# A change to a kernel

A Trainium2 kernel in Tile. Each change is traced through the code before it is run; then its result is given, and at the end why.

## The inputs

From the reference program:

~~~python
D_MODEL = 1024
BATCH = 1
SEQ = 512
DEPTH = 1
GRID_W = 64
CTX_LEN = 256
DN_HEADS = 8
DN_HEAD_DIM = 128
DN_WIDTH = DN_HEADS * DN_HEAD_DIM
SHORT_CONV = 5
CHUNK = 64
POOL_GROUPS = 4
POOL_WINDOWS = (2, 4, 8, 16)
POOL_WIDTH = D_MODEL
POOL_GROUP_DIM = POOL_WIDTH // POOL_GROUPS
D_MIX = DN_WIDTH + POOL_WIDTH
PROJ_SIZES = (3 * DN_WIDTH, 4 * DN_HEADS, DN_WIDTH, POOL_WIDTH, POOL_WIDTH)
D_PROJ = sum(PROJ_SIZES)
PROJ_SPLITS = tuple(int(s) for s in np.cumsum(PROJ_SIZES)[:-1])
EPS = 1e-6
DEPTH_2 = 2
N_HEADS = 8
HEAD_DIM = 64
ATTN_WIDTH = N_HEADS * HEAD_DIM
CONV_CH = 512
CONV_K = 31
D_FF = 2816
D_PLE = 256
Q_BLOCK = 128
FFN_RES = 0.5
Q0 = 0
K0 = Q0 + ATTN_WIDTH
V0 = K0 + ATTN_WIDTH
F0 = V0 + ATTN_WIDTH
C0 = F0 + N_HEADS
GA0 = C0 + 2 * CONV_CH
GC0 = GA0 + D_MODEL
IN_COLS = GC0 + D_MODEL
_drawn_inputs = setup_inputs
def setup_inputs(seed=0):
    out = dict(first_inputs(seed))
    for name, value in second_inputs(seed + 1).items():
        if name != "x":
            out[name + "_2"] = value
    return out
def setup_inputs(seed=0):
    import zlib
    import numpy as np
    out = dict(_drawn_inputs(seed))
    spreads = {}
    factors = {'ctx': 3.077, 'c_ctx': 3.66, 'b_mod': 4.848, 'conv_b_2': 3.861, 'g_ple_2': 5.145}
    for name, (base, spread) in spreads.items():
        noise = np.random.default_rng([zlib.crc32(name.encode()), seed]).standard_normal(out[name].shape)
        drawn = base * np.exp(spread * noise) if base else spread * noise
        out[name] = __import__('jax').numpy.asarray(drawn.astype(out[name].dtype))
    for name, factor in factors.items():
        out[name] = (out[name] * factor).astype(out[name].dtype)
    return out
~~~

## The kernel

This version passes the check below. Parts that the changes do not touch are left out, as marked.

~~~python
import numpy as np
from contextlib import ExitStack
import concourse.bass as bass
import concourse.tile as tile
from concourse import mybir
F32 = mybir.dt.float32
F32R = mybir.dt.float32r
AF = mybir.ActivationFunctionType
ALU = mybir.AluOpType
PSUM = bass.MemoryType.PSUM
P = 128
S = 512
D = 1024
KD = D // P
# ... lines 15 to 17 left out
GRP = 8
UNIT = 4
# ... lines 20 to 72 left out
class Stream:
# ... lines 74 to 77 left out
        self.raw = {}
    def _load(self, u):
# ... lines 80 to 83 left out
        if g not in self.raw:
            self.raw = {g: self.pool.tile([P, GRP * P], F32, tag="wraw", name="wraw", bufs=3)}
# ... lines 86 to 91 left out
        hi = self.pool.tile([P, UNIT * P], F32R, tag="whi", name="whi", bufs=3)
        lo = self.pool.tile([P, UNIT * P], F32R, tag="wlo", name="wlo", bufs=3)
# ... lines 94 to 97 left out
    def get(self, key, n=1):
# ... lines 99 to 104 left out
        hi, lo = self.units[u]
# ... lines 106 to 112 left out
def make_consts(tc, kk, cpool):
    nc = tc.nc
    kk.ident = cpool.tile([P, P], F32, name="ident")
    nc.gpsimd.memset(kk.ident, 0.0)
    nc.gpsimd.affine_select(out=kk.ident, in_=kk.ident, compare_op=ALU.not_equal, fill=1.0, base=0,
                            pattern=[[-1, P]], channel_multiplier=1)
    kk.ones = {}
    for n in (1024, 512):
        t = cpool.tile([P, P], F32, name=f"ones{n}")
        nc.vector.memset(t, 1.0 / n)
        kk.ones[n] = t
    kk.epsb = cpool.tile([P, 1], F32, name="epsb")
    nc.vector.memset(kk.epsb, EPS)
    kk.identr = cpool.tile([P, P], F32R, name="identr")
    nc.vector.tensor_copy(kk.identr, kk.ident)
def mm3(nc, ps, w, x, start, stop):
    wh, wl = w
    xh, xl = x
    nc.tensor.matmul(ps, lhsT=wh, rhs=xh, start=start, stop=False)
    nc.tensor.matmul(ps, lhsT=wh, rhs=xl, start=False, stop=False)
    nc.tensor.matmul(ps, lhsT=wl, rhs=xh, start=False, stop=stop)
def split_scaled(nc, hi, lo, src, scale):
    nc.scalar.activation(hi, src, AF.Copy, scale=scale)
    nc.vector.scalar_tensor_tensor(lo, src, scale, hi.bitcast(F32), op0=ALU.mult, op1=ALU.subtract)
def split(nc, hi, lo, src):
    nc.scalar.copy(hi, src)
    nc.vector.tensor_tensor(lo, src, hi.bitcast(F32), op=ALU.subtract)
def par_col(par, po, name, l, m, j=0):
    o = po[name][0] + (l * po[name][1] + m) * po[name][2] + j
    return par[:, o:o + 1]
def block2(tc, kk, W, h, xp, x0, sq0, p_t, par, out_t):
    nc = tc.nc
    with ExitStack() as ctx:
        cp = ctx.enter_context(tc.tile_pool(name="b2c", bufs=1))
# ... lines 147 to 152 stand in the diff
        CV = ("gh8", "gl8", "gh9", "gl9", "gh10", "gl10", "cy0", "cy1")
        po = kk.paroff
        def pcol(name, l, m, j=0):
            return par_col(par, po, name, l, m, j)
        def tmp(name="t", shape=(P, S), dt=F32):
            return tp.tile(list(shape), dt, tag="t", name=name, bufs=NB)
        def psum(name):
            return acc.tile([P, S], F32, tag="acc", name=name)
        def paux(name, shape=(P, S)):
            return aux.tile(list(shape), F32, tag="aux", name=name)
        qk2 = [[[cp.tile([66, S], F32R, name=f"{n}2{b}{i}") for n in "qk"] for i in range(2)] for b in range(2)]
        ones2 = tmp("ones2")[64:66]
# ... lines 165 to 169 left out
        mt = tmp("mt", (P, P))
# ... lines 171 to 174 left out
        xh, xl = x0
        nx = [[None] * KD, [None] * KD]
        st = K()
        def mtile(i, name, dt=F32R):
            return mp.tile([P, S], dt, tag=f"m{i}", name=name)
        def prep(m, gname, l, alt=False):
            if alt:
                nx[0][m], nx[1][m] = mtile(2 * m, f"nh{m}"), mtile(2 * m + 1, f"nl{m}")
            else:
                nx[0][m] = xp.tile([P, S], F32R, tag=f"xh{m}", name=f"xh{m}")
# ... lines 185 to 189 left out
        def sumsq(m):
# ... lines 191 to 193 left out
            else:
                t = tmp("sqm")
                nc.scalar.activation(t, h[m], AF.Square)
                nc.vector.tensor_tensor(st.sq, st.sq, t, op=ALU.add)
        def rstd(dst, ps, rows=P):
            s = tmp("rs")[:, :dst.shape[-1]]
            nc.scalar.activation(s, ps, AF.Sqrt, bias=kk.epsb)
# ... lines 201 to 204 left out
        def norm(sq=None, n=1024):
            sq = st.sq if sq is None else sq
            ps = paux("ssps")
            nc.tensor.matmul(ps, lhsT=kk.ones[n], rhs=sq, start=True, stop=True)
            R = cp.tile([P, S], F32, tag="R", name="R", bufs=2)
            rstd(R, ps)
            return R
        def proj(name, l, col, ps=None, k_n=KD, x=None):
            ps = psum("pj") if ps is None else ps
            x = (xh, xl) if x is None else x
# ... lines 215 to 218 left out
        def proj_steps(ps, name, l, col):
            for k in range(KD):
                mm3(nc, ps, W.get((name, l, k * P, col)), (xh[k], xl[k]), k == 0, k == KD - 1)
                yield
        def token_sums(sq):
            ps = paux("ts", (P, 8))
            for t in range(4):
                nc.tensor.matmul(ps[:, 2 * t:2 * t + 2], lhsT=sq[:, t * P:t * P + P], rhs=kk.ones[1024][:, 0:2],
# ... lines 227 to 233 stand in the diff
            nc.vector.tensor_tensor(s, v, s, op=ALU.mult)
            nc.vector.scalar_tensor_tensor(r, s, 1.5, r, op0=ALU.add, op1=ALU.mult)
        def spread(r):
            ps = paux("spread")
            for t in range(4):
                nc.tensor.matmul(ps[:, t * P:t * P + P], lhsT=r[:, t:t + 1].to_broadcast([P, P]), rhs=kk.ident,
# ... lines 240 to 247 stand in the diff
            nc.vector.tensor_tensor(v[1], v[1], r[0], op=ALU.mult)
            nc.vector.tensor_tensor(v[1], v[1], r[0], op=ALU.mult)
            nc.vector.tensor_scalar(v[1], v[1], EPS, None, op0=ALU.add)
            token_rstd(r[1], v[1])
            nc.vector.tensor_tensor(r[1], r[1], r[0], op=ALU.mult)
            R = cp.tile([P, S], F32, tag="R", name="R", bufs=2)
            nc.scalar.copy(R, spread(r[1]))
            def scale_h():
                Rh = tmp("Rh")
                nc.scalar.copy(Rh, spread(r[0]))
                for m in range(KD):
                    nc.vector.tensor_tensor(h[m], h[m], Rh, op=ALU.mult)
            return R, scale_h
        def ffn(l, wi, wo, after, first=False):
            if first:
                R, scale_h = first_norm()
            else:
                R = norm()
            for half in range(2):
                gh, gl = [], []
                for jj in range(HALF):
# ... lines 269 to 271 left out
                    a = tmp("fa")
                    nc.vector.tensor_tensor(a, pa, R, op=ALU.mult)
                    nc.scalar.activation(a, a, AF.Silu)
                    b = tmp("fb")
                    nc.vector.tensor_tensor(b, pb, R, op=ALU.mult)
# ... lines 277 to 294 left out
        def mixer(l, after):
            R = norm()
# ... lines 297 to 338 left out
            def conv_steps():
                for cb in range(4):
# ... lines 341 to 344 left out
                    for j in range(29, -1, -1):
                        s = 30 - j
                        nc.vector.scalar_tensor_tensor(yy[:, s:], ca[cb][:, :S - s], pcol("conv_w", l, cb, j),
                                                       yy[:, s:], op0=ALU.mult, op1=ALU.add)
                        yield
                    y.append(yy)
# ... lines 351 to 359 left out
            def heads(hp, qk1, filler):
                rr = [slice(64 * i, 64 * i + 64) for i in range(2)]
                def fill(n):
                    for _ in range(n):
                        next(filler, None)
                pp = [[], []]
                for qb in range(4):
# ... lines 367 to 373 left out
                        nc.tensor.matmul(ps[:, :n], lhsT=q[:, qs], rhs=k[:, :n], start=False, stop=False)
                    fill(FILL[qb])
# ... lines 376 to 382 stand in the diff
                        nc.vector.reciprocal(sm[:, 2:3], sm[:, 1:2])
                        if ENG2["pe"] == "a":
                            nc.scalar.activation(pe, pe, AF.Copy, scale=sm[:, 2:3])
                        else:
                            nc.vector.tensor_scalar(pe, pe, sm[:, 2:3], None, op0=ALU.mult)
                        pp[i].append(pe)
                    taps(TAPS1[qb])
                po_ = paux("o")
                for kb in range(4):
                    n = S - kb * P
                    pts = []
                    for i in range(2):
                        ps = paux("pt")
                        for qb in range(kb, 4):
                            nc.tensor.transpose(ps[:, (qb - kb) * P:(qb - kb) * P + P], pp[i][qb][:, kb * P:kb * P + P],
                                                kk.ident)
                        t = mtile(8 + kb % 2 * 4 + 2 * i, "pt", F32)[:, :n]
                        copy = nc.scalar.copy if ENG2["pt"][i] == "a" else nc.vector.tensor_copy
                        copy(t, ps[:, :n])
                        pts.append(t)
                    fill(FILL[4 + kb])
                    for i, r in enumerate(rr):
# ... lines 405 to 409 left out
                taps(TAPS0)
            pst = paux("sst", (P, 8))
# ... lines 412 to 418 stand in the diff
                wh, wl = W.get(("w_in_2", l, k * P, 1024), 4)
                for t in range(4):
                    ts = slice(t * P, t * P + P)
                    nc.tensor.matmul(vps[t], lhsT=xh[k][:, ts], rhs=wh, start=k == 0, stop=False)
                    nc.tensor.matmul(vps[t], lhsT=xl[k][:, ts], rhs=wh, start=False, stop=False)
                    nc.tensor.matmul(vps[t], lhsT=xh[k][:, ts], rhs=wl, start=False, stop=k == KD - 1)
            vt = [mtile(t, f"vt{t}", F32) for t in range(4)]
            for t in range(4):
                nc.scalar.activation(vt[t], vps[t], AF.Copy, scale=Rt[:, 2 * t:2 * t + 1])
            taps(TAPSV)
            pf = proj("f_2", l, 0)
            z = tmp("z")[0:72]
            nc.vector.tensor_tensor(z, pf[0:72], R[0:72], op=ALU.mult)
            bf = par[0:72, po["b_f"][0] + l:po["b_f"][0] + l + 1]
            nc.vector.tensor_scalar(z, z, bf, None, op0=ALU.add)
            e = tmp("e")[0:72]
            nc.scalar.activation(e, z, AF.Abs)
            nc.scalar.activation(e, e, AF.Exp, scale=-1.0)
            nc.scalar.activation(e, e, AF.Ln, bias=1.0)
            nc.vector.scalar_tensor_tensor(e, z, 0.0, e, op0=ALU.min, op1=ALU.subtract, reverse1=True)
            c = tmp("c")[0:72]
            nc.vector.tensor_tensor_scan(c, e, e, 0.0, op0=ALU.add, op1=ALU.max)
            cs.append(cp.tile([72, S], F32R, tag="cs", name="cs"))
            nc.scalar.copy(cs[0], c)
            nc.vector.tensor_tensor(cs[0][64:72], c[64:72], cs[0][64:72].bitcast(F32), op=ALU.subtract)
            gates = []
            def gate_steps(i):
                pg = psum("pj")
                yield from proj_steps(pg, "w_in_2", l, 2568 + i * P)
                g = tmp("ga")
                nc.vector.tensor_tensor(g, pg, R, op=ALU.mult)
# ... lines 450 to 469 left out
            def conv_out():
                taps(200)
                sq = tmp("ysq")
# ... lines 473 to 513 left out
        def ple(l, after):
            R = norm()
            pr = [gp.tile([P, S], F32, tag=f"gh{8 + k}", name="pr") for k in range(2)]
            ph, pl = [], []
            for k in range(2):
                nc.sync.dma_start(pr[k], p_t[l, k * P:k * P + P, :])
                a, b = gt(k, "h", "ph"), gt(k, "l", "pl")
                split(nc, a, b, pr[k])
                ph.append(a)
                pl.append(b)
            gates = []
            for i in range(KD + 1):
                if i < KD:
                    pg = proj("w_ple_gate_2", l, i * P)
                    g = tmp("pg")
                    nc.vector.tensor_tensor(g, pg, R, op=ALU.mult)
                    nc.scalar.activation(g, g, AF.Sigmoid)
                    gates.append(g)
# ... lines 532 to 538 left out
        for l in range(2):
            ffn(l, "w_ff1_in_2", "w_ff1_out_2", lambda m: prep(m, "g_mix", l), first=l == 0)
            mixer(l, lambda m: prep(m, "g_ff2", l))
            ffn(l, "w_ff2_in_2", "w_ff2_out_2", lambda m: prep(m, "g_ple", l))
            if l == 0:
# ... lines 544 to 551 stand in the diff
        for m in range(KD):
            t = tmp("fin")
            nc.vector.scalar_tensor_tensor(t, h[m], pcol("g_final", 0, m), R, op0=ALU.mult, op1=ALU.mult)
# ... lines 555 to 559 left out
def par_block2(a):
    cols, off, at = [], {}, 0
    def add(name, arr, nb, nj):
        nonlocal at
        cols.append(arr)
        off[name] = (at, nb, nj)
        at += arr.shape[1]
# ... lines 567 to 584 left out
NX = 512
NCX = 256
NT = NX + NCX
# ... lines 588 to 591 left out
PAIRS = [[2 * i, 2 * i + 1, 2 * i + 8, 2 * i + 9] for i in range(4)]
# ... lines 593 to 597 left out
def order1():
# ... lines 599 to 603 left out
    def mod(bs):
# ... lines 605 to 647 left out
def par_block1(a):
    cols, off, at = [], {}, 0
    def add(name, arr):
        nonlocal at
        cols.append(np.asarray(arr, np.float32))
        off[name] = at
        at += arr.shape[1]
    add("gain", blocks(a["norm_gain"], 8))
    add("b_mod", blocks(a["b_mod"], 24))
# ... lines 657 to 663 left out
    add("a_log", np.broadcast_to(np.asarray(a["a_log"]).reshape(1, 16), (P, 16)))
# ... lines 665 to 672 left out
    return out.reshape(4, 512)
def block1(tc, kk, W, h, xp, hp, xt, ctxt, par1, po, rcnt, prep2):
    nc = tc.nc
# ... lines 676 to 686 stand in the diff
        def tmp(name="t", shape=(P, S), dt=F32):
            return tp.tile(list(shape), dt, tag="t", name=name, bufs=5)
        def scaled(key, dst, src, scale=None):
# ... lines 690 to 694 left out
            elif scale is None:
                nc.scalar.copy(dst, src)
# ... lines 697 to 700 left out
        def pchn(name):
            return chn.tile([P, S], F32, tag="chn", name=name)
        def pmis(name):
            return mis.tile([P, S], F32, tag="mis", name=name)
        def triangle(dst, op, fill, pattern, base=0, cm=1, init=0.0):
            nc.gpsimd.memset(dst, init)
            nc.gpsimd.affine_select(out=dst, in_=dst, compare_op=op, fill=fill, base=base,
                                    pattern=pattern, channel_multiplier=cm)
        cons = {}
        for d in range(2):
            t = tmp("tri", (P, P))
            triangle(t, ALU.is_ge, 0.0, [[1, P] if d == 0 else [-1, P]], cm=-1 if d == 0 else 1, init=1.0)
            cons["tri", d] = t
            m = tmp("m", (P, P))
            triangle(m, ALU.is_ge, NEG, [[1, P] if d == 0 else [-1, P]], cm=-1 if d == 0 else 1)
# ... lines 716 to 718 left out
        for b in (16, 32, 64):
# ... lines 720 to 723 left out
            for t in range(2):
                lo = b if t == 0 else 0
                nc.gpsimd.affine_select(out=mv[:, :, t], in_=mv[:, :, t], compare_op=ALU.is_ge, fill=0.0, base=-lo,
                                        pattern=[[-2 * b, g], [0, b]], channel_multiplier=1)
                nc.gpsimd.affine_select(out=mv[:, :, t], in_=mv[:, :, t], compare_op=ALU.is_ge, fill=0.0, base=lo + b - 1,
                                        pattern=[[2 * b, g], [0, b]], channel_multiplier=-1)
# ... lines 730 to 736 stand in the diff
            nc.gpsimd.affine_select(out=zt, in_=zt, compare_op=ALU.not_equal, fill=1.0, base=base,
                                    pattern=[[-1, 16]], channel_multiplier=1)
        nc.vector.tensor_copy(zs, zt)
        DD = []
        for i in range(1):
            lt = cp.tile([112, 16, 16], F32, name=f"Lt{i}")
            nc.gpsimd.memset(lt, 0.0)
            xx = cp.tile([112, 16, 16], F32, name=f"Xx{i}")
            nc.gpsimd.memset(xx, 0.0)
# ... lines 746 to 774 stand in the diff
            for m in range(KD):
                t = cp.tile([P, NX], F32, tag=f"o{m}", name=f"raw{m}")
                nc.sync.dma_start(t, xt[m * P:m * P + P, :])
                raw[0].append(t)
        def load_ctx():
            for tag, m, n in (("E", 0, 3), ("E", 3, 3), ("B", 6, 2)):
                t = cp.tile([P, 3, NCX], F32, tag=tag, name=f"rawc{m}", bufs=2)
                nc.sync.dma_start(t[:, :n], ctxt[m * P:(m + n) * P, :].rearrange("(m p) n -> p m n", p=P))
                raw[1].extend(t[:, j] for j in range(n))
        def load_mod(i):
            for c in MODW[i]:
                if c == "w":
                    t = W.pool.tile([P, 8 * P], F32, tag="wraw", name="mw", bufs=3)
                else:
                    t = cp.tile([P, 8 * P if c == "K" else 12 * P], F32, tag="QK" if c == "K" else c, name="mw", bufs=2)[:, :8 * P]
                W.group(len(mods), t)
                mods.append(t)
        def newton(r, v, s):
            nc.vector.scalar_tensor_tensor(s, r, -0.5, r, op0=ALU.mult, op1=ALU.mult)
            nc.vector.tensor_tensor(s, v, s, op=ALU.mult)
# ... lines 795 to 845 stand in the diff
                early.extend((pacc("px"), (pchn if j else pacc)("pc")[:, :NCX]) for j in range(len(EARLY)))
            for k in range(2 * i, 2 * i + 2):
                for (name, col), (px, pc) in zip(EARLY, early):
                    w = W.get((name, 0, k * P, col))
# ... lines 850 to 862 stand in the diff
        load_mod(3)
        modulated(1)
# ... lines 865 to 871 left out
        def project(col, with_ctx, name="w_in"):
            px = pacc("px")
            pc = pacc("pc")[:, :NCX] if with_ctx else None
            for k in range(KD):
                w = W.get((name, 0, k * P, col))
                if with_ctx:
                    mm3(nc, pc, w, (ch_[k], cl_[k]), k == 0, k == KD - 1)
                mm3(nc, px, w, (xh[k], xl[k]), k == 0, k == KD - 1)
            return px, pc
        def chunk(tc_, tx_, c):
            return tc_[:, c * P:c * P + P] if c < 2 else tx_[:, c * P - NCX:c * P - NCX + P]
        px, pc = early[0]
        abc, abx = tmp("abc")[0:32, :NCX], tmp("abx")[0:32]
        nc.scalar.copy(abc, pc[0:32])
        nc.scalar.copy(abx, px[0:32])
        pt = pmis("abN")
        for c in range(6):
# ... lines 889 to 899 stand in the diff
        nc.scalar.activation(e, e, AF.Exp, scale=-1.0)
        nc.scalar.activation(e, e, AF.Ln, bias=1.0)
        nc.vector.scalar_tensor_tensor(e, z, 0.0, e, op0=ALU.max, op1=ALU.add)
        nc.vector.scalar_tensor_tensor(g_, e, -1.0, ea.unsqueeze(1).to_broadcast([P, 6, 16]), op0=ALU.mult, op1=ALU.mult)
        pg = pmis("G")
# ... lines 905 to 912 left out
        nc.scalar.activation(eG, G, AF.Exp)
        nc.vector.tensor_scalar(negeG, eG, -1.0, None, op0=ALU.mult)
        nc.vector.tensor_tensor(etail, gl, G, op=ALU.subtract)
        nc.scalar.activation(etail, etail, AF.Exp)
# ... lines 917 to 923 stand in the diff
        GT = cp.tile([80, NT], F32R, name="GT")
        for a, b in ((0, 2), (2, 6)):
            pt = pmis("GT")
            for c in range(a, b):
                nc.tensor.transpose(pt[0:80, (c - a) * P:(c - a) * P + P], G2[:, c, :], kk.ident)
# ... lines 929 to 935 stand in the diff
        turn = [0]
        def conv5(px, pc, blk, dst):
# ... lines 938 to 942 left out
            lo = 2 if pc is not None else NCX + 4
            n = NT + 6 - 2 - lo
# ... lines 945 to 951 stand in the diff
                nc.vector.scalar_tensor_tensor(t, u[:, lo + j - 2:lo + j - 2 + n], w[j], t, op0=ALU.mult, op1=ALU.add)
            if dst is None:
                for o, k in ((2, NCX), (NCX + 4, NX)):
                    nc.scalar.activation(u[:, o:o + k], t[:, o - 2:o - 2 + k], AF.Silu)
                return u[:, 2:NT + 4]
# ... lines 957 to 960 left out
        def k_in(hd):
# ... lines 962 to 966 left out
            for a, b in ((0, 2), (2, 6)):
                pt = pmis("kNp")
# ... lines 969 to 975 stand in the diff
                    nc.scalar.activation(junk[:, :P], st.kN[:, c], AF.Square, accum_out=ss[:, 0, c:c + 1])
                else:
                    nc.vector.scalar_tensor_tensor(junk[:, :P], st.kN[:, c], 1.0, st.kN[:, c], op0=ALU.mult, op1=ALU.mult,
                                                   accum_out=ss[:, 0, c:c + 1])
            nc.vector.tensor_scalar(ss[:, 0], ss[:, 0], EPS, None, op0=ALU.add)
            nc.scalar.activation(ss[:, 1], ss[:, 0], AF.Sqrt)
            nc.vector.reciprocal(ss[:, 2], ss[:, 1])
            nc.vector.tensor_tensor(ss[:, 3], ss[:, 0], ss[:, 2], op=ALU.mult)
# ... lines 984 to 990 stand in the diff
            st.rn = ss[:, 1]
            return st
        def v_in(st):
# ... lines 994 to 997 left out
            for a, b in ((0, 2), (2, 6)):
                pt = pmis("vNp")
                for c in range(a, b):
                    nc.tensor.transpose(pt[:, (c - a) * P:(c - a) * P + P], vT[:, tok(c)], kk.ident)
                for c in range(a, b):
                    scaled("vN", st.v[:, c], pt[:, (c - a) * P:(c - a) * P + P], st.rn[:, c:c + 1])
        def q_in(st):
            hd = st.hd
            px, _ = project(hd * P, False)
            st.qT = cp.tile([P, NX], F32, tag="qT", name="qT", bufs=2)
            conv5(px, None, hd, st.qT)
            qs = tmp("qsq")
            nc.scalar.activation(qs, st.qT, AF.Square)
# ... lines 1011 to 1017 stand in the diff
            kc = [st.kT[:, tok(c)] for c in range(6)]
            st.E = E = []
            for d in range(2):
                r = 8 * d + hd
                e = cp.tile([P, 6, P], F32, tag="E", name="E", bufs=2)
                E.append(e)
                for a, b in ((0, 2), (2, 6)):
                    n = (b - a) * P
                    ps = pmis("Ep")
                    nc.tensor.matmul(ps[:, :n], lhsT=zs[:, r:r + 1].to_broadcast([80, P]), rhs=GT[:, a * P:b * P],
                                     start=True, stop=False)
                    nc.tensor.matmul(ps[:, :n].rearrange("p (c r) -> p c r", r=P), lhsT=kk.identr,
                                     rhs=cons["maskr", d].unsqueeze(1).to_broadcast([P, b - a, P]), start=False, stop=True)
                    for c in range(a, b):
                        nc.scalar.activation(e[:, c], ps[:, (c - a) * P:(c - a) * P + P], AF.Exp, bias=negG[:, c, r:r + 1])
            st.B = cp.tile([P, 6, P], F32, tag="B", name="B", bufs=2)
            for c in range(6):
                scaled("B", st.B[:, c], E[1][:, c], st.ga[:, 0, c, 1:2])
            for c in range(6):
                nc.vector.scalar_tensor_tensor(st.B[:, c], E[0][:, c], st.ga[:, 0, c, 0:1], st.B[:, c], op0=ALU.mult, op1=ALU.add)
            for a, b in ((0, 2), (2, 6)):
                ps = pmis("KK")
# ... lines 1040 to 1047 left out
            lr = tmp("lr")[0:48, :256].rearrange("p (r c) -> p r c", c=16)
            nc.sync.dma_start(lr, db.rearrange("m b r c -> (m b) r c"))
# ... lines 1050 to 1057 left out
            st.P = cp.tile([P, 6, 2, P], F32, tag="P", name="Pm", bufs=2)
            st.Q = cp.tile([P, 6, 2, P], F32, tag="Q", name="Qm", bufs=2)
# ... lines 1060 to 1106 left out
        def chains(st):
# ... lines 1108 to 1111 left out
            SS = [cp.tile([P, P], F32, tag=f"S{d}", name="S", bufs=1) for d in range(2)]
            order = ((0, 1, 2, 3, 4, 5), (1, 0, 5, 4, 3, 2))
            seen = set()
            for i in range(6):
                for d in range(2):
# ... lines 1117 to 1121 left out
                    ps = pchn("chn")
                    pa, py = ps[:, 0:P], ps[:, P:2 * P]
                    if i > 0:
                        nc.tensor.matmul(pa, lhsT=kc[c], rhs=Sd, start=True, stop=True)
                        if isx:
                            po2 = pchn("po")
                            pb, po_ = po2[:, 0:P], po2[:, P:2 * P]
                            nc.tensor.matmul(pb, lhsT=st.qT[:, x * P:x * P + P], rhs=Sd, start=True, stop=True)
                        rhs = tp.tile([P, P], F32, tag="rhs", name="rhs", bufs=2)
# ... lines 1131 to 1134 left out
                    if i < 5:
                        y2 = tp.tile([P, P], F32, tag="y2", name="y2", bufs=2)
                        scaled("y2", y2, py, st.ga[:, 1, c, d:d + 1])
# ... lines 1138 to 1142 left out
                    if isx:
                        y1 = tp.tile([P, P], F32, tag="y1", name="y1", bufs=2)
                        scaled("y1", y1, py, st.ga[:, 0, c, d:d + 1])
# ... lines 1146 to 1148 left out
                            scaled("O", O[:, x], pb, eG[:, c, r:r + 1])
                            seen.add(c)
                        nc.tensor.matmul(po_, lhsT=st.QK[:, d, x], rhs=y1, start=True, stop=True)
# ... lines 1152 to 1158 stand in the diff
            nc.vector.scalar_tensor_tensor(f[:, 0], f[:, 0], 1.0 / P, st.sq, op0=ALU.mult, op1=ALU.add)
            nc.scalar.activation(f[:, 1], f[:, 0], AF.Sqrt)
            nc.vector.reciprocal(f[:, 2], f[:, 1])
            newton(f[:, 2], f[:, 0], f[:, 3])
            ps = pmis("oTp")
            for x in range(4):
                scaled("fs", st.O[:, x], st.O[:, x], f[:, 2, x:x + 1])
                nc.tensor.transpose(ps[:, x * P:x * P + P], st.O[:, x], kk.ident)
            nc.vector.scalar_tensor_tensor(z, ps, pcol("dn_gain"), z, op0=ALU.mult, op1=ALU.mult)
            oT.append(z)
        def zproj(hd):
            px, _ = project(3104 + hd * P, False)
# ... lines 1171 to 1194 left out
                        finish(prev, zd)
            prev = st
        for m in range(KD):
# ... lines 1198 to 1209 stand in the diff
        dsp = ((dt[:, 0], dt[:, 1]), (dt[:, 2], yl2[:, 0]))
        yt = cp.tile([P, 3, S], F32R, tag="Q", name="ysp", bufs=2)
        yp = ((yt[:, 0], yt[:, 1]), (yt[:, 2], yl2[:, 1]))
        boxes = [t.rearrange("p (r c) -> p r c", c=64) for t in (qt[:, 1024:], cp.tile([P, S], F32, tag="qT", name="box", bufs=2))]
        zps = [cp.tile([P, 6, P], F32, tag=t, name="zp", bufs=2).rearrange("p c r -> p (c r)")[:, :S] for t in ("kN", "vN")]
        for t in ups:
            nc.gpsimd.memset(t, 0.0)
        nc.gpsimd.memset(rows, 0.0)
        def pool_in(g):
            w = POOLS[g]
            rc = tmp("rcn")
            nc.sync.dma_start(rc, rcnt[g:g + 1, :].to_broadcast([P, S]))
            for e in range(2):
                px, _ = project(4128 + (2 * g + e) * P, False)
                up = ups[e]
                scaled("up", up[:, :, 8:72], px.rearrange("p (r c) -> p r c", c=64))
                cur, lo, hi_, k = up, 8 - w // 2, 72 + w // 2 - 1, 1
                while k < w:
                    s1, s2 = (1, 0) if k == 1 else (k // 2, k // 2)
                    lo, hi_ = lo + s1, hi_ - s2
                    nxt = cns[0] if cur is not cns[0] else cns[1]
                    dst = nxt[:, :, lo:hi_] if 2 * k < w else rows[:, 4:12]
                    if 2 * k == w:
                        lo, hi_ = 8, 72
                    nc.vector.tensor_tensor(dst, cur[:, :, lo - s1:hi_ - s1], cur[:, :, lo + s2:hi_ + s2], op=ALU.add)
                    cur, k = nxt, 2 * k
                box = boxes[e]
                if w == 16:
                    v4 = rns[0]
# ... lines 1239 to 1242 left out
                else:
                    cur, off, lo, hi_, k = rows, 4, -(w // 2), 8 + w // 2 - 1, 1
                    while k < w:
                        s1, s2 = (1, 0) if k == 1 else (k // 2, k // 2)
                        lo, hi_ = lo + s1, hi_ - s2
                        last = 2 * k == w
                        nxt = box if last else rns[0] if cur is not rns[0] else rns[1]
                        if last:
                            lo, hi_ = 0, 8
# ... lines 1252 to 1259 left out
        def pool_mid(g):
            for e in range(2):
                px, _ = project(5152 + (2 * g + e) * P, False)
# ... lines 1263 to 1295 left out
        slots = []
# ... lines 1297 to 1319 left out
def tile_main(tc, xt, ctxt, w1, w2, p1, p2, rcnt, pt, out_t, off1, off2):
    nc = tc.nc
    with ExitStack() as ctx:
        cp = ctx.enter_context(tc.tile_pool(name="cp", bufs=1))
        wp = ctx.enter_context(tc.tile_pool(name="wp", bufs=1))
        hp = ctx.enter_context(tc.tile_pool(name="hp", bufs=1))
        xp = ctx.enter_context(tc.tile_pool(name="xp", bufs=1))
        kk = K()
        kk.sqp = cp
        kk.paroff = off2
        make_consts(tc, kk, cp)
        par = cp.tile([P, p2.shape[1]], F32, name="par2")
# ... lines 1332 to 1360 left out
def kernel(**inputs):
# ... lines 1362 to 1366 left out
    for name, a in arrays.items():
        feed[f"in_{name}_dram"] = a
        args.append(nc.dram_tensor(f"in_{name}_dram", a.shape, mybir.dt.from_np(a.dtype), kind="ExternalInput").ap())
    args.append(nc.dram_tensor("out_0_dram", (D, S), F32, kind="ExternalOutput").ap())
# ... lines 1371 to 1375 left out
~~~

## The check

Each version is built for the chip and then run in the instruction-level simulator with its race detector on. The run must end, and the outputs must be finite and agree with the reference within bounds. A version can fail by a data race, a semaphore race, a deadlock, NaN or inf, wrong values, a read of memory that it has not written, or a refusal by the build. The simulator fills memory that was never written with NaN and refuses most reads of bytes that still belong to an earlier tile. Tile gives a tile its slot at its first write; tiles of one tag take their slots in the order in which the code first writes them, while other ready work may be reordered; a deadlock over slots is found when the kernel is built.

## Change 1, to the kernel above

~~~diff
--- before.py
+++ after.py
@@ -147,6 +147,7 @@
         mp = ctx.enter_context(tc.tile_pool(name="b2m", bufs=1))
         gp = ctx.enter_context(tc.tile_pool(name="b2g", bufs=1))
         tp = ctx.enter_context(tc.tile_pool(name="b2t", bufs=1))
+        sp = ctx.enter_context(tc.tile_pool(name="b2s", bufs=1))
         acc = ctx.enter_context(tc.tile_pool(name="b2a", bufs=BANKS2[0], space=PSUM))
         aux = ctx.enter_context(tc.tile_pool(name="b2u", bufs=BANKS2[1], space=PSUM))
         NB = 6
@@ -227,7 +228,7 @@
                                  start=True, stop=True)
             return ps[:, ::2]
         def token_rstd(r, v):
-            s = cp.tile([P, 4], F32, tag="ts", name="ts", bufs=2)
+            s = sp.tile([P, 4], F32, tag="ts", name="ts", bufs=2)
             nc.scalar.activation(s, v, AF.Sqrt)
             nc.vector.reciprocal(r, s)
             nc.vector.scalar_tensor_tensor(s, r, -0.5, r, op0=ALU.mult, op1=ALU.mult)
@@ -240,8 +241,8 @@
                                  start=True, stop=True)
             return ps
         def first_norm():
-            v = [cp.tile([P, 4], F32, name=f"fv{i}") for i in range(2)]
-            r = [cp.tile([P, 4], F32, name=f"fr{i}") for i in range(2)]
+            v = [sp.tile([P, 4], F32, name=f"fv{i}") for i in range(2)]
+            r = [sp.tile([P, 4], F32, name=f"fr{i}") for i in range(2)]
             for i in range(2):
                 nc.vector.tensor_scalar(v[i], token_sums(sq0[i]), EPS if i == 0 else 0.0, None, op0=ALU.add)
             token_rstd(r[0], v[0])
@@ -376,7 +377,7 @@
                     for i, ps in enumerate(pss):
                         o = ps[:, :n]
                         nc.tensor.matmul(ps[:, qs], lhsT=kk.identr, rhs=maskr, start=False, stop=True)
-                        sm = cp.tile([P, 4], F32, tag="sm", name="sm", bufs=4)
+                        sm = sp.tile([P, 4], F32, tag="sm", name="sm", bufs=4)
                         nc.vector.tensor_reduce(sm[:, 0:1], o, axis=mybir.AxisListType.X, op=ALU.max, negate=True)
                         pe = cp.tile([P, n], F32, tag=f"pe{qb}", name="pe", bufs=2)
                         nc.scalar.activation(pe, o, AF.Exp, bias=sm[:, 0:1], accum_out=sm[:, 1:2])
@@ -412,7 +413,7 @@
             for t in range(4):
                 nc.tensor.matmul(pst[:, 2 * t:2 * t + 2], lhsT=st.sq[:, t * P:t * P + P],
                                  rhs=kk.ones[1024][:, 0:2], start=True, stop=True)
-            Rt = cp.tile([P, 8], F32, tag="Rt", name="Rt")
+            Rt = sp.tile([P, 8], F32, tag="Rt", name="Rt")
             rstd(Rt, pst)
             vps = [psum(f"v{t}") for t in range(4)]
             for k in range(KD):
@@ -544,8 +545,8 @@
                 ple(l, lambda m: prep(m, "g_ff1", 1, alt=True))
             else:
                 ple(l, lambda m: sumsq(m))
-        v = cp.tile([P, 4], F32, name="lv")
-        r = cp.tile([P, 4], F32, name="lr")
+        v = sp.tile([P, 4], F32, name="lv")
+        r = sp.tile([P, 4], F32, name="lr")
         nc.vector.tensor_scalar(v, token_sums(st.sq), EPS, None, op0=ALU.add)
         token_rstd(r, v)
         R = spread(r)
@@ -676,11 +677,12 @@
     with ExitStack() as ctx:
         cp = ctx.enter_context(tc.tile_pool(name="b1c", bufs=1))
         tp = ctx.enter_context(tc.tile_pool(name="b1t", bufs=1))
+        sp = ctx.enter_context(tc.tile_pool(name="b1o", bufs=1))
         dp = ctx.enter_context(tc.tile_pool(name="b1d", bufs=2, space=bass.MemoryType.DRAM))
         acc = ctx.enter_context(tc.tile_pool(name="b1a", bufs=BANKS[0], space=PSUM))
         mis = ctx.enter_context(tc.tile_pool(name="b1m", bufs=BANKS[1], space=PSUM))
         chn = ctx.enter_context(tc.tile_pool(name="b1s", bufs=BANKS[2], space=PSUM))
-        par = cp.tile([P, par1.shape[1]], F32, name="par1")
+        par = sp.tile([P, par1.shape[1]], F32, name="par1")
         nc.sync.dma_start(par, par1)
         def pcol(name, i=0, n=1):
             return par[:, po[name] + i:po[name] + i + n]
@@ -730,7 +732,7 @@
             cons["mk", b] = mk
         onesm = cp.tile([P, P], F32, name="onesm")
         nc.vector.memset(onesm, 1.0)
-        zs = cp.tile([80, 16], F32R, name="zsel")
+        zs = sp.tile([80, 16], F32R, name="zsel")
         zt = tmp("zt", (80, 16))
         nc.gpsimd.memset(zt, 0.0)
         for base in (0, -64):
@@ -746,29 +748,32 @@
             nc.gpsimd.affine_select(out=xx, in_=xx, compare_op=ALU.not_equal, fill=1.0, base=0,
                                     pattern=[[1, 16], [-1, 16]], channel_multiplier=0)
             DD.append((lt, xx))
-        cm = cp.tile([P, 2 * KD + 30], F32, name="cm")
+        cm = sp.tile([P, 2 * KD + 30], F32, name="cm")
         nc.vector.memset(cm, 0.0)
         for i, nme in enumerate(("c", "cc")):
             nc.scalar.activation(cm[:, i:2 * KD:2], pcol(nme, 0, 8), AF.Silu)
-        sum4 = cp.tile([P, 2], F32, name="sum4")
+        ea = sp.tile([P, 16], F32, name="ea")
+        nc.scalar.activation(ea, pcol("a_log", 0, 16), AF.Exp)
+        warm = sp.tile([P, 1], F32, name="warm")
+        nc.scalar.activation(warm, kk.epsb, AF.Sqrt)
+        sum4 = sp.tile([P, 2], F32, name="sum4")
         nc.gpsimd.memset(sum4, 0.0)
         for base in range(0, -P, -32):
             nc.gpsimd.affine_select(out=sum4, in_=sum4, compare_op=ALU.not_equal, fill=1.0, base=base,
                                     pattern=[[-1, 2]], channel_multiplier=1)
-        modv = cp.tile([P, 24, 2], F32, name="modv")
+        modv = sp.tile([P, 24, 2], F32, name="modv")
         def modulation(bs, ps, tiles):
             for k in range(KD):
                 o = k % 4 * 32
                 nc.tensor.matmul(ps[o:o + 32], lhsT=cm[:, 2 * k:2 * k + 32], rhs=tiles(k), start=k < 4, stop=k >= 4)
             row = tmp("mrow")
-            with tc.high_priority():
-                nc.scalar.copy(row, ps)
-                pm = pmis("modT")
-                for j in range(4):
-                    nc.tensor.matmul(pm[:, 2 * j:2 * j + 2], lhsT=row[:, j * P:j * P + P], rhs=sum4, start=True, stop=True)
-                for j in (0, 2):
-                    nc.vector.tensor_tensor(modv[:, bs[j]:bs[j] + 2], pm[:, 2 * j:2 * j + 4].rearrange("p (a b) -> p a b", b=2),
-                                            pcol("b_mod", bs[j], 2).unsqueeze(2).to_broadcast([P, 2, 2]), op=ALU.add)
+            nc.scalar.copy(row, ps)
+            pm = pmis("modT")
+            for j in range(4):
+                nc.tensor.matmul(pm[:, 2 * j:2 * j + 2], lhsT=row[:, j * P:j * P + P], rhs=sum4, start=True, stop=True)
+            for j in (0, 2):
+                nc.vector.tensor_tensor(modv[:, bs[j]:bs[j] + 2], pm[:, 2 * j:2 * j + 4].rearrange("p (a b) -> p a b", b=2),
+                                        pcol("b_mod", bs[j], 2).unsqueeze(2).to_broadcast([P, 2, 2]), op=ALU.add)
         raw = [[], []]
         mods = []
         def load_x():
@@ -795,51 +800,51 @@
             nc.vector.scalar_tensor_tensor(r, s, 1.5, r, op0=ALU.add, op1=ALU.mult)
         def squares(i):
             R, n = raw[i], (NX, NCX)[i]
-            sq = cp.tile([P, NT + 6], F32, tag=f"u{n // NX}", name="sq")[:, :n]
+            nt = n // P
+            sq = sp.tile([P, NT + 6], F32, tag=f"u{n // NX}", name="sq")[:, :n]
             nc.scalar.activation(sq, R[0], AF.Square)
             for m in range(1, KD):
                 t = tmp("sqm")[:, :n]
                 nc.scalar.activation(t, R[m], AF.Square)
                 nc.vector.tensor_tensor(sq, sq, t, op=ALU.add)
-            return sq
-        def rms(i, sq):
-            n = (NX, NCX)[i]
-            nt = n // P
             ps = pmis("ss")[:, :2 * nt]
             for c in range(nt):
                 nc.tensor.matmul(ps[:, 2 * c:2 * c + 2], lhsT=sq[:, c * P:c * P + P], rhs=kk.ones[1024][:, 0:2], start=True, stop=True)
-            v, s, r = (tmp("r3")[:, :nt] for _ in range(3))
+            return ps
+        def rms(i, ps):
+            nt = (NX, NCX)[i] // P
+            v, s, r = (sp.tile([P, 4], F32, name=f"r{i}{j}")[:, :nt] for j in range(3))
             nc.vector.tensor_scalar(v, ps[:, ::2], EPS, None, op0=ALU.add)
             nc.scalar.activation(s, v, AF.Sqrt)
             nc.vector.reciprocal(r, s)
             newton(r, v, s)
-            pr = pmis("rr")[:, :n]
+            pr = pchn("rr")[:, :nt * P]
             for c in range(nt):
                 nc.tensor.matmul(pr[:, c * P:c * P + P], lhsT=r[:, c:c + 1].to_broadcast([P, P]), rhs=kk.ident, start=True, stop=True)
-            R = cp.tile([P, NT + 6], F32, tag=f"u{2 + i}", name="rms")[:, :n]
-            nc.scalar.copy(R, pr)
-            return R
-        A = cp.tile([P, KD, 2], F32, name="A")
+            return pr
+        A = sp.tile([P, KD, 2], F32, name="A")
         xh, xl, ch_, cl_ = [], [], [], []
         def modulated(i):
             a = slice(2 * i, 2 * i + 2)
             nc.vector.scalar_tensor_tensor(A[:, a], modv[:, KD + 2 * i:KD + 2 * i + 2], 1.0,
                                            pcol("gain", 2 * i, 2).unsqueeze(2).to_broadcast([P, 2, 2]), op0=ALU.add, op1=ALU.mult)
-            for m in range(2 * i, 2 * i + 2):
-                a = xp.tile([P, S], F32R, tag=f"xh{m}", name=f"xh{m}")
-                b = xp.tile([P, S], F32R, tag=f"xl{m}", name=f"xl{m}")
-                xh.append(a)
-                xl.append(b)
+            ms = range(2 * i, 2 * i + 2)
+            for m in ms:
+                xh.append(xp.tile([P, S], F32R, tag=f"xh{m}", name=f"xh{m}"))
+                xl.append(xp.tile([P, S], F32R, tag=f"xl{m}", name=f"xl{m}"))
                 c = hp.tile([P, S], F32R, tag=f"h{m}", name=f"cx{m}")
                 ch_.append(c[:, :NCX])
                 cl_.append(c[:, NCX:])
-                for j, hi, lo in ((0, a, b), (1, ch_[m], cl_[m])):
-                    t, sh = raw[j][m], modv[:, m, j:j + 1]
+            for j, his, los in ((0, xh, xl), (1, ch_, cl_)):
+                for m in ms:
+                    t = raw[j][m]
                     nc.vector.scalar_tensor_tensor(t, t, A[:, m, j:j + 1], Rm[j], op0=ALU.mult, op1=ALU.mult)
-                    nc.scalar.activation(hi, t, AF.Identity, bias=sh)
-                    nc.vector.scalar_tensor_tensor(lo, t, sh, hi.bitcast(F32), op0=ALU.add, op1=ALU.subtract)
+                    nc.scalar.activation(his[m], t, AF.Identity, bias=modv[:, m, j:j + 1])
+                for m in ms:
+                    nc.vector.scalar_tensor_tensor(los[m], raw[j][m], modv[:, m, j:j + 1], his[m].bitcast(F32),
+                                                   op0=ALU.add, op1=ALU.subtract)
         def first_modulation(i):
-            modulation(PAIRS[i], pchn("mod"), lambda k: mods[4 * i + k // 2][:, k % 2 * 4 * P:(k % 2 + 1) * 4 * P])
+            modulation(PAIRS[i], pmis("mod"), lambda k: mods[4 * i + k // 2][:, k % 2 * 4 * P:(k % 2 + 1) * 4 * P])
         early = []
         def early_steps(i):
             if not early:
@@ -850,13 +855,13 @@
                     mm3(nc, px, w, (xh[k], xl[k]), k == 0, k == KD - 1)
                     mm3(nc, pc, w, (ch_[k], cl_[k]), k == 0, k == KD - 1)
         W.i = 16 * GRP
-        load_mod(0)
         load_x()
         load_ctx()
-        load_mod(1)
-        load_mod(2)
+        for i in range(3):
+            load_mod(i)
+        ss = [squares(i) for i in range(2)]
+        Rm = [rms(i, ss[i]) for i in range(2)]
         first_modulation(0)
-        Rm = [rms(i, squares(i)) for i in range(2)]
         modulated(0)
         first_modulation(1)
         early_steps(0)
@@ -889,11 +894,9 @@
             nc.tensor.transpose(pt[:, c * 32:c * 32 + 32], chunk(abc, abx, c), kk.ident[0:32, 0:32])
         ptv = pt[:, 0:192].rearrange("p (c r) -> p c r", r=32)
         def gcol(name):
-            return cp.tile([P, 6, 16], F32, name=name)
+            return sp.tile([P, 6, 16], F32, name=name)
         z, e, g_ = (tmp(n)[:, :96].rearrange("p (c r) -> p c r", r=16) for n in ("gz", "ge", "gg"))
         beta = gcol("beta")
-        ea = cp.tile([P, 16], F32, name="ea")
-        nc.scalar.activation(ea, pcol("a_log", 0, 16), AF.Exp)
         nc.vector.tensor_tensor(z, ptv[:, :, 0:16], pcol("dt_bias", 0, 16).unsqueeze(1).to_broadcast([P, 6, 16]), op=ALU.add)
         nc.scalar.activation(beta, ptv[:, :, 16:32], AF.Sigmoid)
         nc.scalar.activation(e, z, AF.Abs)
@@ -917,7 +920,7 @@
         nc.scalar.activation(egl, gl, AF.Exp)
         G2 = tmp("G2")[:, :480].rearrange("p (c r) -> p c r", r=80)
         nc.vector.memset(G2, 0.0)
-        Gr = cp.tile([P, 6, 16], F32R, name="Gr")
+        Gr = sp.tile([P, 6, 16], F32R, name="Gr")
         nc.vector.tensor_copy(Gr, G)
         nc.vector.tensor_copy(G2[:, :, 0:16], Gr.bitcast(F32))
         nc.vector.tensor_tensor(G2[:, :, 64:80], G, Gr.bitcast(F32), op=ALU.subtract)
@@ -929,7 +932,7 @@
             nc.vector.tensor_copy(GT[:, a * P:b * P], pt[0:80, :(b - a) * P])
         us = {}
         for i in range(4):
-            u = cp.tile([P, NT + 6], F32, tag=f"u{i}", name=f"u{i}")
+            u = sp.tile([P, NT + 6], F32, tag=f"u{i}", name=f"u{i}")
             for o in (0, NCX + 2, NT + 4):
                 nc.gpsimd.memset(u[:, o:o + 2], 0.0)
             us[i] = u
@@ -945,7 +948,7 @@
             if pc is not None:
                 scaled("uc", u[:, 2:2 + NCX], pc)
             scaled("ux", u[:, NCX + 4:NT + 4], px)
-            t = tp.tile([P, NT + 2], F32, tag="cv", name="cv", bufs=1)[:, :n]
+            t = sp.tile([P, NT + 2], F32, tag="cv", name="cv", bufs=1)[:, :n]
             w = [pcol("conv_w", blk * 5 + j) for j in range(5)]
             nc.scalar.activation(t, u[:, lo:lo + n], AF.Copy, scale=w[2])
             for j in (0, 1, 3, 4):
@@ -969,7 +972,7 @@
                 for c in range(a, b):
                     nc.tensor.transpose(pt[:, (c - a) * P:(c - a) * P + P], st.kT[:, tok(c)], kk.ident)
                 scaled("kN", st.kN[:, a:b], pt[:, :(b - a) * P].rearrange("p (c r) -> p c r", r=P))
-            ss = cp.tile([P, 4, 6], F32, tag="ssk", name="ssk", bufs=2)
+            ss = sp.tile([P, 4, 6], F32, tag="ssk", name="ssk", bufs=2)
             junk = tmp("junk")
             for c in range(6):
                 if ENG["sq"] == "a":
@@ -984,7 +987,7 @@
             nc.vector.tensor_tensor(ss[:, 3], ss[:, 3], ss[:, 1], op=ALU.add)
             nc.vector.tensor_scalar(ss[:, 1], ss[:, 3], 0.5, None, op0=ALU.mult)
             nc.vector.reciprocal(ss[:, 2], ss[:, 0])
-            st.ga = cp.tile([P, 2, 6, 2], F32, tag="ga", name="ga", bufs=2)
+            st.ga = sp.tile([P, 2, 6, 2], F32, tag="ga", name="ga", bufs=2)
             rec = ss[:, 2].unsqueeze(2).to_broadcast([P, 6, 2])
             nc.vector.tensor_tensor(st.ga[:, 0], beta[:, :, hd::8], rec, op=ALU.mult)
             nc.vector.tensor_tensor(st.ga[:, 1], st.ga[:, 0], etail[:, :, hd::8], op=ALU.mult)
@@ -1011,7 +1014,7 @@
             pq = pmis("ssq")
             for c in range(4):
                 nc.tensor.matmul(pq[:, 2 * c:2 * c + 2], lhsT=qs[:, c * P:c * P + P], rhs=onesm[:, 0:2], start=True, stop=True)
-            st.sq = cp.tile([P, 4], F32, tag="ssq", name="ssq", bufs=2)
+            st.sq = sp.tile([P, 4], F32, tag="ssq", name="ssq", bufs=2)
             nc.vector.tensor_scalar(st.sq, pq[:, 0:8:2], EPS, P * EPS, op0=ALU.add, op1=ALU.mult)
         def pre(st):
             hd = st.hd
@@ -1152,7 +1155,7 @@
                         nc.vector.tensor_tensor(O[:, x], O[:, x], po_, op=ALU.add)
         oT = []
         def finish(st, z):
-            f = cp.tile([P, 4, 4], F32, tag="f", name="f", bufs=2)
+            f = sp.tile([P, 4, 4], F32, tag="f", name="f", bufs=2)
             junk = tmp("junk2")
             for x in range(4):
                 nc.scalar.activation(junk[:, x * P:x * P + P], st.O[:, x], AF.Square, accum_out=f[:, 0, x:x + 1])
@@ -1198,12 +1201,12 @@
             t = hp.tile([P, S], F32, tag=f"h{m}", name=f"h{m}")
             nc.sync.dma_start(t, xt[m * P:m * P + P, :])
             h.append(t)
-        ups = [cp.tile([P, NT + 6], F32, tag=f"u{2 + e}", name="up")[:, :640].rearrange("p (r c) -> p r c", c=80) for e in range(2)]
+        ups = [sp.tile([P, NT + 6], F32, tag=f"u{2 + e}", name="up")[:, :640].rearrange("p (r c) -> p r c", c=80) for e in range(2)]
         cns = [cp.tile([P, 6, P], F32, tag="E", name="cn", bufs=2).rearrange("p c r -> p (c r)")[:, :640].rearrange("p (r c) -> p r c", c=80)
                for _ in range(2)]
         qt = cp.tile([P, 1536], F32, tag="Q", name="rows", bufs=2)
         rows = qt[:, :1024].rearrange("p (r c) -> p r c", c=64)
-        rns = [tp.tile([P, 14, 64], F32, tag="cv", name="rn0", bufs=1),
+        rns = [sp.tile([P, 14, 64], F32, tag="cv", name="rn0", bufs=1),
                cp.tile([P, 14, 64], F32, tag="B", name="rn1", bufs=2)]
         yl2 = cp.tile([P, 2, S], F32R, tag="QK", name="yl2", bufs=2)
         dt = cp.tile([P, 3, S], F32R, tag="P", name="dsp", bufs=2)
~~~

### Trace

1. Hunks in order.
 - Block2 gains SBUF pool `b2s` (`sp`).
 - `ts`, `fv`, `fr`, `sm`, `Rt`, `lv`, `lr` move from `cp` to `sp`; shapes, tags and bufs are kept.
 - Block1 gains `b1o` (`sp`). `par1`, `zsel`, `cm`, `sum4`, `modv`, `A`, `Gr`, gcols, `ssk`, `ga`, `ssq`, `f`, tags `u0..u3` and `cv` move there.
 - `ea` is computed early; new `warm` [P,1]; `high_priority` is dropped.
 - `squares` now ends with the `ss` matmuls in a `mis` bank. `rms` uses six named [P,4] tiles, and its result stays in PSUM (`pchn("rr")`) instead of an SBUF copy in `u2`/`u3`.
 - `modulated` is reordered. `mod` moves from `chn` to `mis`. The loads are reordered, and `Rm` is computed before `first_modulation(0)`.
 - `ups` and `rn0` follow their tags into `sp`.

2. Block2 moves. Does any tag get split between pools? `ts` is written only in `token_rstd`, `sm` only in `heads`, `Rt` once. `fv{i}`, `fr{i}`, `lv` and `lr` are distinct names. `sm` keeps bufs=4 and `ts` bufs=2, so slot waits are as before. `sp` is bound at the top of `with ExitStack()`, before every nested function that reads it. These moves carry no new data flow.

3. Block1 tags. `u{n // NX}` gives u1 for n=512 and u0 for n=256. Later `us` takes u0..u3 and `ups` takes u2,u3, all from `sp`. `cv` is requested with NT+2=770 elements in `conv5` and 14*64=896 in `rns[0]`, both from `sp`; the slot takes the larger, 3584 bytes. The second scratch row `rn1` keeps `cp` tag "B". Nothing printed still asks `cp` for a `u` tag or `tp` for `cv`.

4. Space. The growth is six [P,4] tiles and one [P,1] tile, 100 bytes before padding; all else is moved. The total cannot be formed from the printed lines.

5. Early `ea` and `warm`. `par` is loaded by `nc.sync.dma_start(par, par1)` before `ea` reads it. `a_log` is 16 columns, matching `pcol("a_log", 0, 16)`. `ea` has its own tag, so it survives until `ea.unsqueeze(1)`. `warm` reads `kk.epsb`, which is memset in `make_consts`; its own value is never read. [P,1] to [P,1] on ScalarE from SBUF is legal.

6. `squares(0)`: nt=4, `ps` is `[:, :8]`, four matmuls each write two columns with start=True. The Trainium skill's PSUM page says a first_mm clears bits, not data, over the bank, so earlier columns keep their values; nothing accumulates here. `squares(1)`: nt=2, columns 0..3. `rms(0)` reads `ps[:, ::2]`, four columns, into `r00[:, :4]`; `rms(1)` reads two columns into `r10[:, :2]`. The six names differ, so the two calls do not alias. `newton(r, v, s)` reads r, v and writes s, then r; all are written first by the lines above.

7. `rr` in PSUM. `pchn("rr")[:, :nt * P]` is 512 columns for x and 256 for ctx. Each four- or two-way matmul writes its 128 columns. The reader is `scalar_tensor_tensor(t, t, A[...], Rm[j], ...)` on VectorE: t in SBUF, Rm in PSUM. Only one tensor input is in PSUM, and `A` is an SBUF pointer scalar, so the two-PSUM-input fault of the PSUM page does not arise. Output t is in SBUF. Widths agree: raw[0][m] is [P,512], raw[1][m] is [P,256].

8. Can the held `rr` tiles starve `chn`? Both live until the last `modulated`. `early_steps(0)` runs after `modulated(0)` and takes `pacc` for px and pc at j=0, then `pacc` px and `pchn` pc for j=1. The `chn` demand is therefore 2 + (len(EARLY) - 1). With two entries this is 3 banks; `acc` needs 3 held at once. If `chn` had only 2, the early pc would wait for an `rr` release. The matmuls behind it would hold `whi`/`wlo` (3 slots), hence `wraw`, which `load_mod(3)` may also need for the modulation that `modulated(3)` waits on: a possible cycle. `BANKS` and `EARLY` are left out. The eight banks split 3/2/3 would fit, and moving `mod` out of `chn` leaves exactly rr, rr and pc there. This stays open, and nothing printed shows it failing.

9. `mis` demand. ss0 and ss1 are held briefly; `rms(0)` depends on ss0 only and frees it. Then `mod` is held until `nc.scalar.copy(row, ps)`, and `modT` until the two `modv` adds. Even one bank would drain in order, because `modT` waits only for `row`'s copy to release `mod`. The peak in flight is small and no tile here outlives its step.

10. `mod` in a `mis` bank: for k=0..3, o=0,32,64,96 with start=True, each a different quadrant; k=4..7 add with start=False. The PSUM page gives the zero region as bank × quadrants written, so the four starts do not clear one another. At k=7 the weight slice is columns 14..45 of 46, inside `cm`.

11. `modulated(i)`. i=0: ms=0,1; xh, xl, ch_ and cl_ get entries 0 and 1. i=1 adds 2 and 3; i=3 adds 6 and 7. So `his[m]` indexes the tile just appended, provided the calls run 0..3; the last calls are partly left out but unaltered. Per j: t is multiplied for each m, then hi = t + shift, then in the second loop lo = (t + shift) - hi. `raw[j][m]` is not rewritten between. The name `a` stays the slice and is no longer rebound, and A[:, m] was written for both ms before use.

12. Order change: `modulated(0)` reads modv for PAIRS[0] = 0,1,8,9. A uses modv 8,9 and the shift uses 0,1; both come from `first_modulation(0)`, which still precedes it. Removing `high_priority` alters priority only; tile dependencies still give the waits. The `row` tmp, tag "t" with 5 slots, now has less pressure, since three `r3` tmps are gone.

13. Loads. x and ctx go first, then mod tiles 0..11 in the same relative order, so `W.group(len(mods), t)` sees the same indices and `wraw` the same sequence. x uses `o{m}`; ctx uses E twice and B once, within two slots each. `MODW` is left out, but its tag sequence is unaltered.

14. Weighing. Values, shapes and initialisation all hold. The riskiest new access is `pchn("rr")` living across `early_steps`; the line that most nearly closes it is `modulation(PAIRS[i], pmis("mod"), ...)`, which takes the transient bank out of `chn`, though the bank count itself is unseen. Second is SBUF space, with growth of about a hundred bytes. A pass is expected; a slot deadlock is the leading alternative.

Verdict before the run: it passes the check (chance of passing: 84 in 100).

### Result

The version passed the check.

## Why change 1 passed

A near version deadlocked:

~~~text
DeadlockException: Deadlock detected!
Tile up_5828 (needed by I-5841, InstMemset from kernel.py::1219) is waiting for a slot of tag 'u2' of pool 'b1o' (bufs=1); all of that tag's slots are held by u2_658.
Tile up_5829 (needed by I-5842, InstMemset from kernel.py::1219) is waiting for a slot of tag 'u3' of pool 'b1o' (bufs=1); all of that tag's slots are held by u3_662.
Tile r3_286 (needed by I-289, InstActivation from kernel.py::818) is waiting for a slot of tag 'r3' (without tag= or offset=, a tile's tag is its name) of pool 'b1o' (bufs=1); all of that tag's slots are held by r3_285.
[cut]
~~~

From that version to this one:

~~~diff
--- before.py
+++ after.py
@@ -814,5 +814,5 @@
         def rms(i, ps):
             nt = (NX, NCX)[i] // P
-            v, s, r = (sp.tile([P, 4], F32, name="r3")[:, :nt] for _ in range(3))
+            v, s, r = (sp.tile([P, 4], F32, name=f"r{i}{j}")[:, :nt] for j in range(3))
             nc.vector.tensor_scalar(v, ps[:, ::2], EPS, None, op0=ALU.add)
             nc.scalar.activation(s, v, AF.Sqrt)
~~~

The risky place is the scratch of `rms`. `v`, `s` and `r` are alive together: `newton(r, v, s)` reads `v` after `s` and `r` have been written. The line that keeps this right is `v, s, r = (sp.tile([P, 4], F32, name=f"r{i}{j}")[:, :nt] for j in range(3))`. Pool `b1o` has bufs=1 and a tile without a tag takes its name as tag, so the six names give six slots.

The near version wrote `name="r3"` with no tag. All three tiles then shared one slot. The message shows it: `r3_286`, needed by an InstActivation, waits while `r3_285` holds the slot. These are evidently `s`, written by `nc.scalar.activation(s, v, AF.Sqrt)`, and `v`, which that instruction reads and `newton` reads later. `v` can be released only after instructions that need `s`. The `u2` and `u3` lines in the message are likely downstream, since `ups` comes far later. The older code drew three `tmp("r3")` tiles from tag "t" with bufs=5, which protected it there.

The deciding rule, default tag plus bufs slots, is stated by the message. Tile finds the deadlock at build, so nothing reaches a chip.

The trace in hindsight. The forecast was right. Step 6 decided it: "The six names differ, so the two calls do not alias"; it did not say that the three tiles inside one call also need separate slots under bufs=1, and step 14 ranked `rr` in `chn` as riskiest instead.

Step 8 says "`acc` needs 3 held at once". With its own two-entry case, `(pacc("px"), (pchn if j else pacc)("pc")[:, :NCX])` takes px and pc, then px, which is 3, so the count stands. Step 4's 6*16+4 = 100 bytes also recounts. 

Steps 4, 8, 11 and 13 rested on left-out lines; step 8 guessed at `BANKS` and `EARLY`. The pass settles that bank and SBUF space suffice in this build.

To carry over. When scratch tiles move from a shared multi-slot tag to a bufs=1 pool, check that every tile alive at the same time has its own name or tag, or shares a tag with enough `bufs`, because an untagged tile's name is its tag.
